# A change to a kernel

A Trainium2 kernel in raw Bass. Each change is traced through the code before it is run; then its result is given, and at the end why.

## The inputs

From the reference program:

~~~python
D_MODEL = 1024
BATCH = 1
SEQ = 512
DEPTH = 2
DEC_BATCH = 8
DEC_SEQ = 8
PAST_LEN = 2048
PAGE_SIZE = 128
HEAD_DIM = 64
MIX_WIDTH = D_MODEL
NSA_HEADS = 8
NSA_KV_HEADS = 2
NSA_GROUP = NSA_HEADS // NSA_KV_HEADS
NSA_WIDTH = NSA_HEADS * HEAD_DIM
KV_W = NSA_KV_HEADS * HEAD_DIM
CONV_CH = MIX_WIDTH - NSA_WIDTH
N_BRANCH = 3
CMP_BLOCK = 32
CMP_STRIDE = 16
CMP_HIDDEN = 128
SEL_BLOCK = 64
N_SELECT = 16
WINDOW = 512
CONV_WIDTH = 31
D_FF = 2816
FFN_CONV_WIDTH = 3
ROPE_THETA = 10000.0
EPS = 1e-6
Q_BLOCK = 128
GATE_COLS = NSA_HEADS * N_BRANCH
IN_COLS = NSA_WIDTH + 6 * KV_W + GATE_COLS + 2 * CONV_CH
kernel_name = "hymba_nsa_conformer_convffn_step"
~~~

The reference program's inputs, by name, type and shape:

~~~text
x_prompt: float32 [1, 512, 1024]
x_sample: float32 [8, 8, 1024]
cache_k_cmp: float32 [2, 160, 128, 2, 64]
cache_v_cmp: float32 [2, 160, 128, 2, 64]
cache_k_slc: float32 [2, 160, 128, 2, 64]
cache_v_slc: float32 [2, 160, 128, 2, 64]
state_k_win: float32 [2, 8, 512, 2, 64]
state_v_win: float32 [2, 8, 512, 2, 64]
state_conv: float32 [2, 8, 30, 512]
state_ffn_conv: float32 [2, 8, 2, 2816]
page_table: int32 [8, 16]
attn_norm: float32 [2, 1024]
w_in: float32 [2, 1024, 2328]
q_norm: float32 [2, 64]
k_norm: float32 [2, 3, 64]
kc_norm: float32 [2, 64]
cmp_pos: float32 [2, 32, 64]
cmp_w1_k: float32 [2, 2048, 128]
cmp_w2_k: float32 [2, 128, 64]
cmp_w1_v: float32 [2, 2048, 128]
cmp_w2_v: float32 [2, 128, 64]
conv_w: float32 [2, 31, 512]
conv_b: float32 [2, 512]
conv_ln_g: float32 [2, 512]
conv_ln_b: float32 [2, 512]
w_out: float32 [2, 1024, 1024]
ffn_norm: float32 [2, 1024]
w_up: float32 [2, 1024, 5632]
ffn_conv_w: float32 [2, 3, 2816]
ffn_conv_b: float32 [2, 2816]
w_down: float32 [2, 2816, 1024]
~~~

## The kernel

This version passes the check below. Parts that the changes do not touch are left out, as marked.

~~~python
from collections import defaultdict
from contextlib import ExitStack
import concourse.bass as bass
import numpy as np
from concourse import mybir
F32 = mybir.dt.float32
BF16 = mybir.dt.bfloat16
I32 = mybir.dt.int32
U32 = mybir.dt.uint32
ALU = mybir.AluOpType
ACT = mybir.ActivationFunctionType
X = mybir.AxisListType.X
ds = bass.ds
P = 128
DM, SEQ, DEPTH, DB, DS, PAST, PAGE = 1024, 512, 2, 8, 8, 2048, 128
HD, NH, NKV, G = 64, 8, 2, 4
CC = 512
DFF = 2816
WIN, CW, FW = 512, 31, 3
# ... lines 20 to 22 left out
SCALE = HD ** -0.5
NEG = -1e30
NS = DB * DS
NT = SEQ + NS
HN = NT // 2
KD = DM // P
CT = CC // P
FT = DFF // P
QKVC = NH * HD + 6 * NKV * HD + 3 * NH
# ... lines 32 to 37 left out
CHUNK = 16
NPAIR = CHUNK // 2
NCS = (PAST - 32) // CHUNK + 1
NCP = (SEQ - 32) // CHUNK + 1
# ... lines 42 to 48 left out
FS0 = FW - 1 + SEQ
FWD = FS0 + DB * FSEG
FO_W = FWD - (FW - 1)
KVB = NH * HD
GB0 = KVB + 6 * P
def host_tables():
    f = np.float32
    half = HD // 2
# ... lines 57 to 65 left out
    causal = np.zeros((P, SEQ), f)
    causal[:, SEQ - P:] = np.where(q[None, :] <= q[:, None], 0, NEG)
    cmpm = np.zeros((P, 4, NCP), f)
    seen = np.ones((P, 4), f)
    for t in range(4):
        end = np.arange(NCP) * CHUNK + 31
        cmpm[:, t] = np.where(end[None, :] <= (t * P + q)[:, None], 0, NEG)
        seen[:, t] = (t * P + q) >= 31
    row = np.arange(P) % DS
# ... lines 75 to 82 left out
    lower = np.tile((np.arange(NCAND)[None, :] < np.arange(NCAND)[:, None]).astype(f).reshape(1, -1), (P, 1))
    rr = np.arange(P)
    grp = ((rr[:, None] // 32 == rr[None, :] // 32) & (rr[:, None] % DS == rr[None, :] % DS)).astype(f)
    sub = (np.arange(P) % (PAGE // CHUNK)).astype(f).reshape(P, 1)
    return {"c_rope": rope, "c_causal": causal, "c_cmpm": cmpm.reshape(P, -1), "c_seen": seen,
# ... lines 88 to 93 stand in the diff
    xT = np.ascontiguousarray(x.T.reshape(KD, P, NT).transpose(1, 0, 2))
    w_in = a["w_in"].reshape(DEPTH, KD, P, -1)
    qkv = w_in[..., :QKVC].reshape(DEPTH, KD, P, NCH, CHW).transpose(0, 3, 2, 1, 4)
    glu = w_in[..., QKVC:].reshape(DEPTH, KD, P, 2, CT, P).transpose(0, 4, 3, 2, 1, 5)
    wo = a["w_out"].reshape(DEPTH, KD, P, KD, P)
    won = a["w_out"][:, :NH * HD].reshape(DEPTH, 2, G, HD, KD, P).transpose(0, 4, 1, 3, 2, 5).reshape(DEPTH, KD, P, G, P)
# ... lines 100 to 111 left out
    rep = np.broadcast_to(rep[:, None], (DEPTH, P, rep.shape[1]))
    w2 = np.concatenate([a["cmp_w2_k"], a["cmp_w2_v"]], 2)
    par = np.concatenate([cols("attn_norm", KD), cols("ffn_norm", KD), conv, pos, ff, rep, w2], 2)
    assert par.shape == (DEPTH, P, PARW)
    hist = np.zeros((DEPTH, P, CT, DB, XSEG), f)
    hist[..., :CW - 1] = a["state_conv"].reshape(DEPTH, DB, CW - 1, CT, P).transpose(0, 4, 3, 1, 2)
    def blocks(name):
        return a[name].reshape(DEPTH, NPOOL, 8, 8, 2, NKV, HD).transpose(0, 1, 4, 6, 2, 3, 5)
    kvc = np.stack([blocks("cache_k_cmp"), blocks("cache_v_cmp")], 5).reshape(DEPTH, NPOOL, P, 256)
    ksT = a["cache_k_slc"].reshape(DEPTH, NPOOL, 8, 16, NKV, HD).transpose(0, 1, 4, 5, 3, 2).reshape(DEPTH, NPOOL, P, P)
    kwT = a["state_k_win"].reshape(DEPTH, DB, P, 4, NKV, HD).transpose(0, 1, 4, 5, 3, 2).reshape(DEPTH, DB, P, WIN)
# ... lines 123 to 128 left out
def build(nc, I, O):
    ctx = ExitStack()
    with ctx:
        def sb(name, shape, dt=F32):
            return ctx.enter_context(nc.sbuf_tensor(name, shape, dt))
        xT = sb("xT", [P, KD, NT])
        catT = sb("catT", [P, KD, NT])
        XC = sb("XC", [P, CT, XW])
        WR = sb("WR", [P, 4, KD, P])
        rA = sb("rA", [P, KD * NT])
        rB = sb("rB", [P, 2 * FT * P])
        rC = sb("rC", [P, FT * NT])
        rD = sb("rD", [P, 8192])
        ident = sb("ident", [P, P])
        ones = sb("ones", [P, P])
        causal = sb("causal", [P, SEQ])
        cmpm = sb("cmpm", [P, 4 * NCP])
        seen = sb("seen", [P, 4])
        winm = sb("winm", [P, WIN])
        newm = sb("newm", [P, DS])
        ov = sb("ov", [P, NCAND])
        lower = sb("lower", [P, NCAND * NCAND], BF16)
        grp = sb("grp", [P, P])
        rope = sb("rope", [P, 5 * HD])
        par = sb("par", [P, PARW])
        posb = sb("posb", [P, 2])
        MS = sb("MS", [P, 5 * 14])
        RS = sb("RS", [P, 5 * 14])
        KM = sb("KM", [P, 4])
        nhalf = sb("nhalf", [P, 14])
# ... lines 159 to 165 stand in the diff
        sub = sb("sub", [P, 1])
        idx = sb("idx", [P, DEPTH * DB], I32)
        pgs = sb("pgs", [1, DB * 16], I32)
        PcT = sb("PcT", [P, P])
        ps = ctx.enter_context(nc.psum_tensor("ps", [P, 8, 512], F32))
        PV, FP = par[:, PV0:FP0], par[:, FP0:GN0]
        Gn, kcg, w2 = par[:, GN0:KG0], par[:, KG0:W20], par[:, W20:PARW]
        hT = rA[:, :].rearrange("p (k n) -> p k n", k=KD)
        WD = rB[:, :].rearrange("p (s n) -> p s n", s=2)
        Z = rC[:, 0:5 * QKVC].rearrange("p (t c) -> p t c", t=5)
        o = 5 * QKVC
        QT = rC[:, o:o + G * NT].rearrange("p (g n) -> p g n", g=G)
        o += G * NT
        KT = rC[:, o:o + 2 * NT].rearrange("p (b n) -> p b n", b=2)
        o += 2 * NT
        lnsq = [rC[:, o + 576 * i:o + 576 * (i + 1)] for i in range(2)]
        lnmu = rC[:, o + 1152:o + 1728]
        lnrs = lnmu
        CX = [[rC[:, a + 254 * i:a + 254 * (i + 1)] for i in range(2)] for a in (o, 5504)]
        CG = [[rC[:, a + 508 + 254 * i:a + 508 + 254 * (i + 1)] for i in range(2)] for a in (o, 5504)]
        o += 1016
        KcT = [rC[:, o + P * i:o + P * (i + 1)] for i in range(5)]
        Vc = [rC[:, o + P * (5 + i):o + P * (6 + i)] for i in range(5)]
        thl = [rC[:, 4096 + 576 * i:4672 + 576 * i] for i in range(2)]
        DG = rD[:, 0:CW * P]
        kvc = [rD[:, 0:4096], WR[:, :, :, :].rearrange("p s k n -> p (s k n)")]
        actT = rC[:, :].rearrange("p (f n) -> p f n", f=FT)
        lowf = catT[:, 0:2, :].rearrange("p k n -> p (k n)")[:, 0:NCAND * NCAND]
# ... lines 194 to 201 stand in the diff
        VN = [[rA[0:DS, 2704 + 512 * q + 256 * e:2960 + 512 * q + 256 * e] for e in range(2)] for q in range(2)]
        osb = rA[:, 3728:3856]
        ksT = [rB[:, 2048 * e:2048 * (e + 1)] for e in range(2)]
        vsl = [rC[:, 2048 * e:2048 * (e + 1)] for e in range(2)]
        PTS = [rB[:, 4096:5632].rearrange("p (k n) -> p k n", k=12), rC[:, 4096:5504].rearrange("p (k n) -> p k n", k=11)]
# ... lines 207 to 213 left out
        upf = [rD[:, 3564 + 576 * i:4140 + 576 * i] for i in range(2)]
        FS = rD[:, 4716:4716 + FT * 18].rearrange("p (f n) -> p f n", f=FT)
        gates_dram = nc.dram_tensor("gates_scratch", (NS, 24), F32, kind="Internal").ap()
        names = ("x_in0 x_in1 x_in2 x_in3 const_in pages_in const_ok idx_made setup par_in hist_in w1_in uc_out "
                 "wr_in0 wr_in1 wr_in2 wr_in3 wd_in0 wd_in1 unit_made z_made z_kept down_made sq_made sq_summed mu_made "
                 "var_made std_made h_made glu_gate glu_done conv_made diag_made pe_conv_made pe_conv_kept mu_taken "
                 "ln_made ln_tanh conv_done head_sq head_ms head_rs qk_done kv_out gates_out gates_in tr_made tr_kept "
                 "posb_made posb_kept kv_in0 kv_in1 xt_tr xt_cp hid_made cmp_in cmp_half cmp_th cmp_g cmp_out kn_sq kn_ms kn_rs kn_made "
                 "kct_made kct_kept vct_kept sc_made masked exped p_ready pt_made pt_kept o_made o_kept ks_in vs_in "
                 "win_in0 win_in1 pv_done qb_made small_made slc_made win_made cmp_max cmp_exp pc_ready pct_made pct_kept w_exped stw_made stw_kept o_ready ot_made "
                 "imp_made w_masked s_masked s_exped st_made st_kept s_kept x_upd ff_kept gb_ready gc_done "
                 "fs_saved ff_tanh act_done gb_zero ff_out y_out bulk_out dve_step").split()
        sh = {n: ctx.enter_context(nc.semaphore(n)) for n in names}
        def counter():
            seen_of = defaultdict(int)
            def count(name, k=1):
                seen_of[name] += k
                return sh[name], seen_of[name]
            return seen_of, count
# ... lines 233 to 238 left out
        def _(sp):
            seen_of, count = counter()
            def ring(s, src):
                seen_of["unit_made"] += 1
                if seen_of["unit_made"] > 4:
                    sp.wait_ge(sh["unit_made"], seen_of["unit_made"] - 4)
                sp.dma_start(flat(WR[:, s]), src).then_inc(sh[f"wr_in{s}"], 16)
            def qkv(l, ch):
                sp.dma_start(WD[:, ch % 2, 0:KD * CHW], I["w_qkv"][l, ch]).then_inc(sh[f"wd_in{ch % 2}"], 16)
# ... lines 248 to 251 left out
            def fetch_cmp(l, b):
                for g, page in enumerate(pages(b)):
                    sp.dma_start(kvc[b % 2][:, 256 * g:256 * (g + 1)],
                                 I["kvc"][l, ds(page, 1)].rearrange("a p e -> (a p) e")).then_inc(sh[f"kv_in{b % 2}"], 16)
            def fetch_window(l, p):
                for e in range(2):
                    sp.dma_start(KwT[p % 2][e], I["kwT"][l, 2 * p + e]).then_inc(sh[f"win_in{p % 2}"], 16)
                    sp.dma_start(vwin[p % 2][e], I["state_v_win"][l, 2 * p + e].rearrange("(p j) h d -> p (j h d)", j=4)).then_inc(sh[f"win_in{p % 2}"], 16)
            def fetch_new(l, p):
                for e in range(2):
                    b = 2 * p + e
                    vn = VN[p % 2][e]
                    sp.dma_start(vn[:, 0:P], O["s_v_slc"][l, b].rearrange("s h d -> s (h d)")).then_inc(sh[f"win_in{p % 2}"], 16)
                    sp.dma_start(vn[:, P:2 * P], O["s_v_win"][l, b, WIN - DS:WIN].rearrange("s h d -> s (h d)")).then_inc(sh[f"win_in{p % 2}"], 16)
            def fetch_keys(l, p):
                for e in range(2):
                    for g, page in enumerate(pages(2 * p + e)):
                        sp.dma_start(ksT[e][:, P * g:P * (g + 1)],
                                     I["ksT"][l, ds(page, 1)].rearrange("a p e -> (a p) e")).then_inc(sh["ks_in"], 16)
            def down(l, m):
                sp.dma_start(WD[:, m % 2], I["w_down"][l, m]).then_inc(sh[f"wd_in{m % 2}"], 16)
            for i in range(4):
                sp.dma_start(xT[:, 2 * i:2 * i + 2, :], I["x"][:, 2 * i:2 * i + 2, :]).then_inc(sh[f"x_in{i}"], 16)
            sp.dma_start(pgs[:, :], I["page_table"].rearrange("b m -> (b m)").rearrange("(a n) -> a n", a=1)).then_inc(sh["pages_in"], 16)
            for l in range(DEPTH):
                for s in range(4):
                    ring(s, I["w_glu"][l, s])
                if l:
                    sp.wait_ge(*count("down_made", KD))
                for ch in range(2):
                    qkv(l, ch)
                if l:
                    sp.wait_ge(*count("ff_out", 16))
                sp.dma_start(rD[:, 4096:8192], I["w1"][l]).then_inc(sh["w1_in"], 16)
                for s in range(4):
                    ring(s, I["w_glu"][l, 4 + s])
                for ch in range(2, NCH):
                    sp.wait_ge(*count("z_made", 5))
                    qkv(l, ch)
                sp.wait_ge(*count("z_made", 10))
                sp.wait_ge(*count("glu_done", CT))
                sp.dma_start(O["uc"][l], XC[:, :, SEQ:XW]).then_inc(sh["uc_out"], 16)
                sp.wait_ge(sh["pages_in"], 16)
                fetch_cmp(l, 1)
                sp.wait_ge(*count("pe_conv_made"))
                fetch_cmp(l, 0)
                fetch_keys(l, 0)
                sp.wait_ge(*count("conv_made", CT - 1))
                sp.wait_ge(*count("uc_out", 16))
                if l + 1 < DEPTH:
                    sp.dma_start(XC[:, :, XS0:XW], I["hist"][l + 1].rearrange("p (c n) -> p c n", c=CT)).then_inc(sh["hist_in"], 16)
                fetch_window(l, 0)
                sp.wait_ge(*count("hid_made", 4))
# ... lines 305 to 311 stand in the diff
                fetch_window(l, 1)
                fetch_new(l, 1)
                for p in range(NPR):
                    sp.wait_ge(*count("slc_made"))
                    if p + 1 < NPR:
                        fetch_keys(l, p + 1)
                        for e in range(2):
                            sp.wait_ge(*count("hid_made", 2))
# ... lines 320 to 324 left out
                    sp.wait_ge(*count("pv_done"))
# ... lines 326 to 334 left out
                if l + 1 < DEPTH:
                    sp.wait_ge(*count("act_done", FT))
                    sp.dma_start(par[:, :], I["par"][l + 1]).then_inc(sh["par_in"], 16)
                for m in range(2, KD):
                    sp.wait_ge(sh["down_made"], l * KD + m - 1)
                    down(l, m)
            for k in range(KD):
                sp.wait_ge(sh["x_upd"], (DEPTH * 2 - 1) * KD + k + 1)
                sp.dma_start(O["y"][:, k, :], xT[:, k, :]).then_inc(sh["y_out"], 16)
            sp.wait_ge(sh["y_out"], 16 * KD)
        @block.gpsimd
        def _(pool):
            seen_of, count = counter()
# ... lines 348 to 358 left out
            def gather_values(l, p):
                for e in range(2):
                    gather(vsl[e], I["cache_v_slc"].rearrange("l n (c j) h d -> (l n c) (j h d)", j=CHUNK), chunks(l, 2 * p + e), "vs_in")
# ... lines 362 to 365 left out
            def layer(l):
# ... lines 367 to 371 left out
                for n, name in enumerate(order):
                    pool.dma_start(O["p_" + name][l].rearrange("a (t p) h d -> p (a t) (h d)", p=P),
                                   Z[:, 0:4, KVB + n * P:KVB + (n + 1) * P]).then_inc(sh["kv_out"], 16)
                for n, name in enumerate(order):
                    src = Z[0:NS, 4, KVB + n * P:KVB + (n + 1) * P]
                    dst = O["s_" + name][l] if n < 4 else O["s_" + name][l, :, WIN - DS:WIN]
                    pool.dma_start(dst.rearrange("b s h d -> b s (h d)"), src).then_inc(sh["kv_out"], 16)
                pool.dma_start(gates_dram, Z[0:NS, 4, GB0:GB0 + 24]).then_inc(sh["gates_out"], 16)
                key_rsqrt(NCP)
# ... lines 381 to 386 left out
                        pool.dma_start(GR[r0:r0 + DS, :].rearrange("i (b r) -> i b r", b=NPR),
                                       gates_dram.rearrange("(b a i) (k r) -> i b a k r", a=2, i=DS, r=3)[:, :, e, hg, :]).then_inc(sh["gates_in"], 16)
                if l == 0:
                    for d, s in (("s_k_win", "state_k_win"), ("s_v_win", "state_v_win")):
# ... lines 391 to 397 stand in the diff
                        key_rsqrt(NCS)
                        key_rsqrt(NCS)
                    pool.wait_ge(*count("pv_done"))
                    if p + 1 < NPR:
# ... lines 402 to 420 left out
        def _(pe):
            mm, tr = pe.matmul, pe.transpose
            seen_of, count = counter()
            pe.wait_ge(sh["const_ok"], 4)
            def square_sum(k, bank, bufs, n):
                pe.wait_ge(*count("sq_made"))
                for hf in range(2):
                    ins = mm(ps[:, bank + hf, 0:HN], ones[:, :], bufs[k % 2][:, hf * HN:(hf + 1) * HN], start=k == 0, stop=k == n - 1)
                ins.then_inc(sh["sq_summed"], 1)
            def unit(w, rhs, bank, K=KD, each=None):
                for k in range(K):
                    if each:
                        pe.wait_ge(*count(each))
                    for hf in range(2):
                        ins = mm(ps[:, bank + hf, 0:HN], w[:, k * P:(k + 1) * P], rhs[:, k, hf * HN:(hf + 1) * HN],
# ... lines 436 to 503 left out
            def sample_second(l, b, n, cg):
                pe.wait_ge(sh["vct_kept" if n else "kct_kept"], NJOB * l + b + 1)
                second(n, NCS, ps[0:NCS, 2 + b % 2 if n else 6, 0:P], sample_pick, cg)
            def keys_T(nb):
                pe.wait_ge(*count("kn_made"))
                tr(ps[:, 6, P:P + nb], KN[0:nb, :], ident[0:nb, 0:nb]).then_inc(sh["kct_made"], 1)
            def prompt_hidden(l):
                for n in range(2):
                    for t in range(4):
                        ins = tr(ps[:, n, t * P:(t + 1) * P], Z[:, t, KVB + n * P:KVB + (n + 1) * P], ident[:, :])
                    ins.then_inc(sh["xt_tr"], 1)
                for n in range(2):
                    pe.wait_ge(*count("xt_cp"))
                    xt = PTX[n].rearrange("p (j h r) -> p j h r", j=NPAIR, h=2)
                    for j in range(16):
                        ins = mm(ps[:, 4 + 3 * n, 0:2 * NCP].rearrange("p (h r) -> p h r", h=2), w1[n][:, j, :],
                                 xt[:, j % NPAIR, :, j // NPAIR:j // NPAIR + NCP], start=j == 0, stop=j == 15)
                    ins.then_inc(sh["hid_made"], 1)
            def hidden(l, b, n):
# ... lines 523 to 526 left out
                for j in range(16):
                    o = n * 16 + (j % NPAIR) * 2
                    rhs = src.rearrange("p (c e) -> p c e", e=32)[:, j // NPAIR:j // NPAIR + NCS, o:o + 2]
                    ins = mm(ps[:, 4 + 3 * n, 0:2 * NCS].rearrange("p (c h) -> p c h", h=2), w1[n][:, j, :], rhs,
                             start=j == 0, stop=j == 15)
                ins.then_inc(sh["hid_made"], 1)
            def compress(l):
# ... lines 534 to 538 left out
                keys_T(NCP)
                sample_second(l, 0, 0, CG[0])
                hidden(l, 1, 0)
                sample_second(l, 0, 1, CG[0])
                hidden(l, 1, 1)
                keys_T(NCS)
                sample_second(l, 1, 0, CG[0])
# ... lines 546 to 599 stand in the diff
                        o, w = ((j * P, P) if j < 16 else (2056 + (j - 16) * P, P) if j < 20
                                else (2048, DS) if j == 20 else (2568, DS) if j == 21 else (2576, NCS))
                        ins = tr(ps[0:w, bank, k * P:(k + 1) * P], S[:, o:o + w], ident[:, :])
                    return ins
                pe.wait_ge(*count("qb_made"))
                for p in range(NPR):
                    ob = [ps[64 * e:64 * (e + 1)] for e in range(2)]
                    q = [QB[:, 2 * p + e, :] for e in range(2)]
                    pe.wait_ge(*count("ks_in", 512))
                    for n in (2, 3, 0, 1):
                        if n == 3:
                            pe.wait_ge(sh["vct_kept"], NJOB * l + 2 * p + 3)
                        if n == 1 and l * NPR + p:
                            pe.wait_ge(sh["s_kept"], l * NPR + p)
                        for e in range(2):
                            ins = mm(ob[e][:, n, :].rearrange("p (t g s) -> p t g s", t=4, g=16), q[e],
# ... lines 616 to 618 left out
                    pe.wait_ge(sh["kct_kept"], NJOB * l + 2 * p + 3)
                    for e in range(2):
                        ins = mm(ob[e][:, 6, :], q[e], KwT[p % 2][e], start=True, stop=True)
                    for n in range(2):
                        for e in range(2):
                            b = 2 * p + e
                            ins = mm(ob[e][:, 7, n * DS:(n + 1) * DS], q[e], KT[:, n, SEQ + b * DS:SEQ + (b + 1) * DS], start=True, stop=True)
                    ins.then_inc(sh["win_made"], 1)
                    for e in range(2):
                        ins = mm(ob[e][:, 5, 16:16 + NCS], q[e], KcT[(2 * p + e) % 4][:, 0:NCS], start=True, stop=True)
# ... lines 629 to 634 left out
                    mm(ps[0:NCS, 5, 256:384], S[:, 2576:2576 + NCS], grp[:, :], start=True, stop=True).then_inc(sh["pct_made"], 1)
                    pe.wait_ge(*count("w_exped"))
                    turn(range(16, 20), 6).then_inc(sh["stw_made"], 1)
                    pe.wait_ge(*count("pct_kept"))
                    mm(ps[:, 5, 384:384 + NCAND], PcT[0:NCS, :], ov[0:NCS, :], start=True, stop=True).then_inc(sh["imp_made"], 1)
# ... lines 640 to 643 left out
                    for n in range(4):
                        turn(range(4 * n, 4 * n + 4), n).then_inc(sh["st_made"], 1)
                    turn(range(20, 23), 5).then_inc(sh["st_made"], 1)
# ... lines 647 to 658 left out
                    pe.wait_ge(*count("vs_in", 32))
                    def weigh(col, j, rows, value, start, stop):
                        for e in range(2):
                            ins = mm(ob[e][:, 0, col:col + P], PTS[j // 12][0:rows, j % 12, 64 * e:64 * (e + 1)], value(e), start=start, stop=stop)
                        return ins
# ... lines 664 to 669 left out
                    weigh(2 * P, 22, NCS, lambda e: Vc[(2 * p + e) % 4][0:NCS, :], True, True).then_inc(sh["pv_done"], 1)
# ... lines 671 to 674 left out
                    tr(ps[:, 1, 0:P], osb, ident[:, :]).then_inc(sh["ot_made"], 1)
                pe.wait_ge(sh["s_kept"], (l + 1) * NPR)
                pe.wait_ge(*count("conv_done", 4))
            def mix(l):
                for n in range(KD):
                    if n >= 3:
                        pe.wait_ge(*count("x_upd"))
                    ring_unit(n, catT, 2 * (n % 3)).then_inc(sh["unit_made"], 1)
# ... lines 683 to 730 left out
        def _(act):
            seen_of, count = counter()
            def copy(out, in_):
                return act.activation(out, in_, ACT.Copy)
# ... lines 735 to 748 left out
            def glu(l):
                for c in range(CT):
# ... lines 751 to 754 left out
                    act.activation(halves(gth[c % 2]), ps[:, b0:b0 + 2, 0:HN], ACT.Tanh, scale=0.5).then_inc(sh["glu_gate"], 1)
                act.wait_ge(*count("glu_done", 2))
            def head_squares(t, m):
# ... lines 758 to 762 left out
                act.activation(SQ[t % 2][0:m, 512:896].rearrange("p (j n) -> p j n", j=3),
                               zt[:, KVB:KVB + 6 * P].rearrange("p (j x n) -> p j x n", j=3, x=2)[:, :, 0, :], ACT.Square).then_inc(sh["head_sq"], 1)
            def middle(l):
                for ch in range(NCH):
                    for t, m in TT:
                        act.wait_ge(*count("z_made"))
                        copy(Z[0:m, t, ch * CHW:(ch + 1) * CHW], ps[0:m, t, 0:CHW]).then_inc(sh["z_kept"], 1)
                act.wait_ge(*count("posb_made"))
                copy(posb[:, :], ps[:, 7, 0:2]).then_inc(sh["posb_kept"], 1)
                act.wait_ge(*count("z_kept", 20))
                wcol = 16 + 34 * (CT - 1)
                for k in range(CW):
                    act.activation(DG[:, k * P:(k + 1) * P], ident[:, :], ACT.Copy, scale=PV[:, wcol + k:wcol + k + 1]).then_inc(sh["diag_made"], 1)
# ... lines 776 to 778 left out
                act.activation(catT[:, KD - 1, 0:SEQ], ps[:, 0, :], ACT.Identity, bias=PV[:, wcol + CW:wcol + CW + 1])
                act.activation(catT[:, KD - 1, SEQ:NT], ps[:, 1, 0:NS], ACT.Identity, bias=PV[:, wcol + CW:wcol + CW + 1]).then_inc(sh["pe_conv_kept"], 1)
                head_squares(*TT[2])
                for c in range(CT):
                    act.wait_ge(*count("mu_taken"))
                    square(c, lnsq, catT[:, CT + c, :])
# ... lines 785 to 789 left out
                for t, m in TT:
                    act.wait_ge(*count("tr_made"))
                    copy(QT[:, :, t * P:t * P + m], ps[:, (2 * t) % 4, 0:G * m].rearrange("p (g n) -> p g n", g=G)).then_inc(sh["tr_kept"], 1)
                    act.wait_ge(*count("tr_made"))
                    copy(KT[:, :, t * P:t * P + m], ps[:, (2 * t + 1) % 4, 0:2 * m].rearrange("p (g n) -> p g n", g=2)).then_inc(sh["tr_kept"], 1)
                for n in range(2):
                    act.wait_ge(*count("xt_tr"))
                    to = PTX[n].rearrange("p (j h r) -> p j h r", j=NPAIR, h=2)
                    of = ps[:, n, :].rearrange("p (r j q) -> p j r q", j=NPAIR, q=2)
                    for q in range(2):
                        for h in range(2):
                            ins = copy(to[HD * q:HD * (q + 1), :, h], of[HD * h:HD * (h + 1), :, :, q])
                    ins.then_inc(sh["xt_cp"], 1)
            def tanhed(cg, nb):
                act.wait_ge(*count("cmp_in"))
                act.activation(cg[:, 0:2 * nb], cg[:, 0:2 * nb], ACT.Tanh, scale=0.7978845608028654).then_inc(sh["cmp_th"], 1)
# ... lines 806 to 808 left out
            def values_kept(nb, to, bank):
                act.wait_ge(*count("cmp_out"))
                copy(to[0:nb, :], ps[0:nb, bank, 0:P]).then_inc(sh["vct_kept"], 1)
            def keys_kept(nb, to):
                act.wait_ge(*count("kct_made"))
                copy(to[:, 0:nb], ps[:, 6, P:P + nb]).then_inc(sh["kct_kept"], 1)
            def compress(l):
                tanhed(CG[0][0], NCP)
                tanhed(CG[0][1], NCP)
                keys_squared(NCP)
                values_kept(NCP, Vc[4], 2)
                tanhed(CG[0][0], NCS)
                keys_kept(NCP, KcT[4])
                tanhed(CG[0][1], NCS)
                keys_squared(NCS)
                values_kept(NCS, Vc[0], 2)
                tanhed(CG[0][0], NCS)
                keys_kept(NCS, KcT[0])
                tanhed(CG[0][1], NCS)
# ... lines 828 to 862 stand in the diff
                    act.wait_ge(*count("ln_made"))
                    if c >= 2:
                        act.wait_ge(*count("conv_done"))
                    act.activation(thl[c % 2], catT[:, CT + c, :], ACT.Tanh, scale=0.5).then_inc(sh["ln_tanh"], 1)
                act.wait_ge(*count("conv_done", 2))
            def decode(l):
                for p in range(NPR):
# ... lines 870 to 873 left out
                    act.activation(sc, ps[:, 5, 16:16 + NCS], ACT.Exp, bias=st[:, 1:2], scale=SCALE, accum_out=st[:, 2:3]).then_inc(sh["cmp_exp"], 1)
                    act.wait_ge(*count("w_masked"))
                    act.activation(S[:, 2056:2576], S[:, 2056:2576], ACT.Exp, bias=st[:, 15:16], scale=SCALE, accum_out=st[:, 17:18]).then_inc(sh["w_exped"], 1)
                    act.wait_ge(*count("pct_made"))
                    copy(PcT[0:NCS, :], ps[0:NCS, 5, 256:384]).then_inc(sh["pct_kept"], 1)
                    act.wait_ge(*count("stw_made"))
                    copy(PTS[1][:, 4:8, :], ps[:, 6, :].rearrange("p (k n) -> p k n", n=P)).then_inc(sh["stw_kept"], 1)
# ... lines 881 to 883 left out
                    act.activation(S[:, 0:2056], S[:, 0:2056], ACT.Exp, bias=st[:, 14:15], scale=SCALE, accum_out=st[:, 16:17]).then_inc(sh["s_exped"], 1)
# ... lines 885 to 887 left out
                    for n in range(4):
                        act.wait_ge(*count("st_made"))
                        copy(PTS[n // 3][:, 4 * n % 12:4 * n % 12 + 4, :], ps[:, n, :].rearrange("p (k n) -> p k n", n=P)).then_inc(sh["st_kept"], 1)
                    act.wait_ge(*count("st_made"))
                    copy(PTS[1][0:DS, 8:10, :], ps[0:DS, 5, 0:2 * P].rearrange("p (k n) -> p k n", n=P))
                    copy(PTS[1][0:NCS, 10, :], ps[0:NCS, 5, 2 * P:3 * P]).then_inc(sh["st_kept"], 1)
                    if more:
                        keys_squared(NCS)
                        values_kept(NCS, Vc[b2 % 4], 2)
                        keys_kept(NCS, KcT[b2 % 4])
                        tanhed(CG[1][1], NCS)
                        keys_squared(NCS)
                        values_kept(NCS, Vc[b2 % 4 + 1], 3)
                        keys_kept(NCS, KcT[b2 % 4 + 1])
                    act.wait_ge(*count("ot_made"))
                    for h in range(2):
                        hp = slice(HD * h, HD * (h + 1))
# ... lines 905 to 907 left out
            def expand(l):
                act.wait_ge(*count("gb_zero"))
                act.wait_ge(*count("unit_made", KD))
                for f in range(FT):
# ... lines 912 to 921 left out
                    copy(seg[:, :, FW - 1:FSEG], ps[:, b0 + 1, SEQ - HN:HN].rearrange("p (b n) -> p b n", b=DB)).then_inc(sh["gb_ready"], 1)
# ... lines 923 to 925 left out
                    copy(halves(upf[f % 2]), ps[:, b0 + 2:b0 + 4, 0:HN]).then_inc(sh["ff_kept"], 1)
                    act.wait_ge(*count("gc_done"))
                    act.activation(thf[f % 2][:, 0:FO_W], gcf[f % 2][:, 0:FO_W], ACT.Tanh, scale=0.5).then_inc(sh["ff_tanh"], 1)
# ... lines 929 to 953 left out
        def _(dve):
            tt, ts, stt = dve.tensor_tensor, dve.tensor_scalar, dve.scalar_tensor_tensor
            seen_of, count = counter()
# ... lines 957 to 959 left out
            def setup():
                dve.wait_ge(sh["const_in"], 16 * 12)
                dve.wait_ge(sh["const_ok"], 4)
                ts(idx[:, 0:DB], pgi[:, :], float(PAGE // CHUNK), sub[:, 0:1], ALU.mult, ALU.add).then_inc(sh["setup"], 1)
# ... lines 964 to 966 left out
                ts(idx[:, DB:2 * DB], idx[:, 0:DB], float(NPOOL * PAGE // CHUNK), None, ALU.add).then_inc(sh["idx_made"], 1)
            def rstd(bank, width, out):
                ts(halves(out), ps[:, bank:bank + 2, 0:HN], 1.0 / width, EPS, ALU.mult, ALU.add).then_inc(sh["var_made"], 1)
# ... lines 970 to 976 left out
            def glu(l):
                dve.wait_ge(*count("hist_in", 16))
                for c in range(CT):
# ... lines 980 to 986 left out
                    tt(xc[:, XS0:XW].rearrange("p (b n) -> p b n", b=DB)[:, :, CW - 1:XSEG],
                       gth[q][:, SEQ:NT].rearrange("p (b n) -> p b n", b=DB),
                       ps[:, b0 + 1, SEQ - HN:HN].rearrange("p (b n) -> p b n", b=DB), ALU.mult).then_inc(sh["glu_done"], 1)
            def convolve(l):
                dve.wait_ge(*count("glu_done", CT))
                for c in range(CT - 1):
# ... lines 993 to 995 left out
                    for k in range(CW):
                        w = PV[:, 16 + 34 * c + k:17 + 34 * c + k]
                        if k == 0:
                            bias = PV[:, 16 + 34 * c + CW:17 + 34 * c + CW]
# ... lines 1000 to 1007 left out
            def head_means(t):
# ... lines 1009 to 1012 left out
                ts(ms, ms, 1.0 / HD, EPS, ALU.mult, ALU.add).then_inc(sh["head_ms"], 1)
# ... lines 1014 to 1047 left out
            def heads_and_ln(l):
# ... lines 1049 to 1055 left out
                for c in range(CT):
                    tt(catT[:, CT + c, :], catT[:, CT + c, :], lnmu, ALU.subtract).then_inc(sh["mu_taken"], 1)
# ... lines 1058 to 1064 left out
                for c in range(CT):
                    y = catT[:, CT + c, :]
                    step(tt(y, y, lnrs, ALU.mult))
                    ts(y, y, PV[:, 16 + 34 * c + 32:16 + 34 * c + 33], PV[:, 16 + 34 * c + 33:16 + 34 * c + 34], ALU.mult, ALU.add).then_inc(sh["ln_made"], 1)
            def gelu_in(n, nb, s):
                dve.wait_ge(*count("hid_made"))
                x, g = CX[s][n][:, 0:2 * nb], CG[s][n][:, 0:2 * nb]
                step(ts(x, ps[:, 4 + 3 * n, 0:2 * nb], posb[:, n:n + 1], None, ALU.add))
# ... lines 1073 to 1075 left out
                ts(x, x, 0.5, None, ALU.mult).then_inc(sh["cmp_half"], 1)
# ... lines 1077 to 1081 left out
            def key_means(nb):
                dve.wait_ge(*count("kn_sq"))
                step(dve.tensor_reduce(KM[0:nb, 0:2], KN[0:nb, :].rearrange("p (h d) -> p h d", h=2), X, ALU.add))
                ts(KM[0:nb, 0:2], KM[0:nb, 0:2], 1.0 / HD, EPS, ALU.mult, ALU.add).then_inc(sh["kn_ms"], 1)
            def key_norm(nb):
                kn = KN[0:nb, :].rearrange("p (h d) -> p h d", h=2)
                dve.wait_ge(*count("kn_rs"))
                step(tt(kn, ps[0:nb, 6, 0:P].rearrange("p (h d) -> p h d", h=2), KM[0:nb, 2:4].unsqueeze(2).to_broadcast([nb, 2, HD]), ALU.mult))
                tt(kn, kn, kcg[0:nb, :].unsqueeze(1).to_broadcast([nb, 2, HD]), ALU.mult).then_inc(sh["kn_made"], 1)
            def compress(l):
                gelu_in(0, NCP, 0)
                gelu_in(1, NCP, 0)
                gelu_out(0, NCP, 0)
                gelu_out(1, NCP, 0)
                key_means(NCP)
                key_norm(NCP)
                for b in range(2):
                    for n in range(2):
                        dve.wait_ge(sh["cmp_out"], 2 * (NJOB * l + b) + n + 1)
                        gelu_in(n, NCS, 0)
                        gelu_out(n, NCS, 0)
                    key_means(NCS)
# ... lines 1104 to 1140 stand in the diff
                    dve.wait_ge(*count("ln_tanh"))
                    step(ts(thl[c % 2], thl[c % 2], 0.5, 0.5, ALU.mult, ALU.add))
                    tt(y, y, thl[c % 2], ALU.mult).then_inc(sh["conv_done"], 1)
            def decode(l):
                s = st
# ... lines 1146 to 1149 left out
                for h in range(2):
                    hp = slice(HD * h, HD * (h + 1))
                    for g in range(G):
                        ins = dve.tensor_copy(QB[hp, :, 32 * h + 8 * g:32 * h + 8 * g + 8],
                                              QT[hp, g, SEQ:NT].rearrange("p (b i) -> p b i", b=DB))
                ins.then_inc(sh["qb_made"], 1)
                dve.wait_ge(*count("gates_in", 256))
                for p in range(NPR):
# ... lines 1158 to 1165 left out
                    ts(s[:, 1:2], s[:, 0:1], -SCALE, None, ALU.mult).then_inc(sh["cmp_max"], 1)
                    step(dve.tensor_reduce(s[:, 13:14], s[:, 9:11], X, ALU.max))
                    ts(s[:, 15:16], s[:, 13:14], -SCALE, None, ALU.mult).then_inc(sh["w_masked"], 1)
                    dve.wait_ge(*count("cmp_exp"))
                    step(ts(s[:, 3:4], s[:, 2:3], 1e-30, None, ALU.max))
                    step(dve.reciprocal(s[:, 3:4], s[:, 3:4]))
                    ts(sc, sc, s[:, 3:4], None, ALU.mult).then_inc(sh["pc_ready"], 1)
# ... lines 1173 to 1196 left out
                    ts(s[:, 14:15], s[:, 12:13], -SCALE, None, ALU.mult).then_inc(sh["s_masked"], 1)
# ... lines 1198 to 1225 left out
            def expand(l):
                seen_of["unit_made"] += 2 * FT
                for f in range(FT):
# ... lines 1229 to 1241 left out
                    stt(af[:, SEQ:NT].rearrange("p (b n) -> p b n", b=DB), seg, 0.5,
                        up[:, SEQ:NT].rearrange("p (b n) -> p b n", b=DB), ALU.mult, ALU.mult).then_inc(sh["act_done"], 1)
# ... lines 1244 to 1273 left out
    arrays, I, O = {}, {}, {}
# ... lines 1275 to 1279 left out
        I[name] = nc.dram_tensor("in_" + name, a.shape, mybir.dt.from_np(a.dtype), kind="ExternalInput").ap()
    for name, shape in OUTS:
# ... lines 1282 to 1294 left out
~~~

## The check

Each version is built for the chip and then run in the instruction-level simulator with its race detector on. The run must end, and the outputs must be finite and agree with the reference within bounds. A version can fail by a data race, a semaphore race, a deadlock, NaN or inf, wrong values, a read of memory that it has not written, or a refusal by the build. The simulator fills memory that was never written with NaN and refuses most reads of bytes that still belong to an earlier tile.

## Change 1, to the kernel above

~~~diff
--- before.py
+++ after.py
@@ -88,6 +88,7 @@
             "c_ident": np.eye(P, dtype=f), "c_winm": winm, "c_newm": newm, "c_ov": ov, "c_lower": lower, "c_sub": sub, "c_grp": grp}
 PV0, FP0, GN0, KG0, W20, PARW = 0, 168, 608, 864, 928, 1056
 TAIL = XW - XS0
+BANKS = [3, 3, 5, 5]
 def host_layouts(a):
     f = np.float32
     x = np.concatenate([a["x_prompt"][0], a["x_sample"].reshape(NS, DM)], 0)
@@ -159,7 +160,7 @@
         KN = sb("KN", [P, P])
         QB = sb("QB", [P, DB, 64])
         GR = sb("GR", [P, NPR * 3])
-        st = sb("st", [P, 2 * 16])
+        st = sb("st", [P, 48])
         MX = sb("MX", [P, P + 64])
         impv = sb("impv", [P, 2 * NCAND])
         pgi = sb("pgi", [P, DB], I32)
@@ -194,8 +195,11 @@
         SQ = [rA[:, 896 * i:896 * (i + 1)] for i in range(2)]
         R1, R2 = rA[:, 1792:2688], rA[:, 2688:3584]
         PTX = [rA[:, 3584 + 512 * i:4096 + 512 * i] for i in range(2)]
-        PB = [rA[:, 1056 * i:1056 * (i + 1)] for i in range(2)]
-        PT = [rA[:, 2112 + 1152 * i:2112 + 1152 * (i + 1)].rearrange("p (k n) -> p k n", k=9) for i in range(2)]
+        PB = [[rA[:, 512 * i:512 * (i + 1)] for i in range(4)], [Z[:, i, 0:512] for i in range(4)]]
+        PC = [rA[:, 2048 + 32 * i:2048 + 32 * i + NCP] for i in range(4)]
+        PT = [[a.rearrange("p (k n) -> p k n", n=P) for a in b] for b in (
+              [rA[:, 2176 + 512 * i:2688 + 512 * i] for i in range(4)] + [rA[:, 4224:4480]],
+              [rB[:, 4096 + 512 * i:4608 + 512 * i] for i in range(3)] + [rC[:, 9976:10488], rC[:, 10488:10744]])]
         S = rA[:, 0:2704]
         KwT = [[XC[:, e, CW - 1:XS0] for e in range(2)], [rC[:, 6520 + WIN * e:6520 + WIN * (e + 1)] for e in range(2)]]
         vwin = [[XC[:, 2 + e, CW - 1:XS0] for e in range(2)], [rC[:, 7544 + WIN * e:7544 + WIN * (e + 1)] for e in range(2)]]
@@ -305,7 +309,7 @@
                 fetch_cmp(l, 2)
                 sp.wait_ge(*count("hid_made", 2))
                 fetch_cmp(l, 3)
-                sp.wait_ge(*count("o_kept", 32))
+                sp.wait_ge(*count("o_kept", 16))
                 sp.wait_ge(*count("kv_out", 16 * 12))
                 fetch_new(l, 0)
                 sp.wait_ge(*count("qb_made"))
@@ -391,7 +395,7 @@
                         pool.dma_start(O[d].rearrange("l b w h d -> (l b) (w h d)")[:, 0:(WIN - DS) * P],
                                        I[s].rearrange("l b w h d -> (l b) (w h d)")[:, DS * P:WIN * P]).then_inc(sh["bulk_out"], 16)
                 pool.wait_ge(*count("kv_out", 16 * 12))
-                pool.wait_ge(*count("o_kept", 32))
+                pool.wait_ge(*count("o_kept", 16))
                 gather_values(l, 0)
                 for p in range(NPR):
                     if p + 1 < NPR:
@@ -546,54 +550,65 @@
                 sample_second(l, 1, 1, CG[0])
                 pe.wait_ge(sh["vct_kept"], NJOB * l + 3)
             def prompt(l):
-                def scores(u):
-                    g, h, t = u // 8, u // 4 % 2, u % 4
-                    if u >= 1:
-                        pe.wait_ge(*count("masked"))
+                def scores(v):
+                    g, t = v // 4, v % 4
+                    if v:
+                        pe.wait_ge(*count("masked", 2))
                     n = (t + 1) * P
-                    hp = slice(HD * h, HD * (h + 1))
-                    q = QT[hp, g, t * P:(t + 1) * P]
-                    mm(ps[:, u % 2, 0:n], q, KT[hp, 0, 0:n], start=True, stop=True)
-                    mm(ps[:, 2 + u % 2, 0:n], q, KT[hp, 1, 0:n], start=True, stop=True)
-                    mm(ps[:, 4, 64 * (u % 2):64 * (u % 2) + NCP], q, KcT[4][hp, 0:NCP], start=True, stop=True).then_inc(sh["sc_made"], 1)
-                def turn_p(u):
-                    t = u % 4
-                    pb = PB[u % 2]
-                    pe.wait_ge(*count("p_ready"))
-                    for e, (o, cnt) in enumerate(((0, t + 1), (512, t + 1), (1024, 1))):
-                        seen_of["pt_kept"] += 1
-                        if seen_of["pt_kept"] > 2:
-                            pe.wait_ge(sh["pt_kept"], seen_of["pt_kept"] - 2)
-                        for k in range(cnt):
-                            w = P if e < 2 else NCP
-                            ins = tr(ps[0:w, 6 + (3 * u + e) % 2, k * P:(k + 1) * P], pb[:, o + k * P:o + k * P + w], ident[:, :])
-                        ins.then_inc(sh["pt_made"], 1)
-                def weigh(u, base):
-                    t = u % 4
-                    pt = PT[u % 2]
-                    pe.wait_ge(sh["pt_kept"], base + 3 * u + 3)
-                    seen_of["o_kept"] += 1
-                    if seen_of["o_kept"] > 1:
-                        pe.wait_ge(sh["o_kept"], seen_of["o_kept"] - 1)
-                    out = ps[:, 5, (u % 2) * P:(u % 2 + 1) * P]
-                    for k in range(t + 1):
-                        mm(out, Z[:, k, KVB + 3 * P:KVB + 4 * P], pt[:, k, :], start=k == 0, stop=False)
-                        mm(out, Z[:, k, KVB + 5 * P:KVB + 6 * P], pt[:, 4 + k, :], start=False, stop=False)
-                    mm(out, Vc[4][0:NCP, :], pt[0:NCP, 8, :], start=False, stop=True).then_inc(sh["o_made"], 1)
-                base = seen_of["pt_kept"]
+                    hp = [slice(HD * h, HD * (h + 1)) for h in range(2)]
+                    q = [QT[hp[h], g, t * P:(t + 1) * P] for h in range(2)]
+                    for e in range(2):
+                        for h in range(2):
+                            mm(ps[:, 2 * e + h, 0:n], q[h], KT[hp[h], e, 0:n], start=True, stop=True)
+                    for h in range(2):
+                        ins = mm(ps[:, 4, 64 * h:64 * h + NCP], q[h], KcT[4][hp[h], 0:NCP], start=True, stop=True)
+                    ins.then_inc(sh["sc_made"], 1)
+                def next_bank():
+                    seen_of["pt_kept"] += 1
+                    if seen_of["pt_kept"] > 2:
+                        pe.wait_ge(sh["pt_kept"], seen_of["pt_kept"] - 2)
+                    return 6 + seen_of["pt_kept"] % 2
+                def turn(v):
+                    t, pb = v % 4, PB[v % 2]
+                    for h in range(2):
+                        pe.wait_ge(*count("p_ready"))
+                        tiles = [(e, k) for e in range(2) for k in range(t + 1)]
+                        for i in range(0, len(tiles), 4):
+                            bank = next_bank()
+                            for j, (e, k) in enumerate(tiles[i:i + 4]):
+                                ins = tr(ps[:, bank, j * P:(j + 1) * P], pb[2 * h + e][:, k * P:(k + 1) * P], ident[:, :])
+                            ins.then_inc(sh["pt_made"], 1)
+                    bank = next_bank()
+                    for h in range(2):
+                        ins = tr(ps[0:NCP, bank, h * P:(h + 1) * P], PC[2 * (v % 2) + h], ident[:, :])
+                    ins.then_inc(sh["pt_made"], 1)
+                def weigh(v):
+                    t, pt = v % 4, PT[v % 2]
+                    pe.wait_ge(sh["pt_kept"], seen_of["pt_kept"])
+                    if v:
+                        pe.wait_ge(*count("o_kept"))
+                    out = [ps[HD * h:HD * (h + 1), 5, 0:P] for h in range(2)]
+                    for e in range(2):
+                        for k in range(t + 1):
+                            j = e * (t + 1) + k
+                            for h in range(2):
+                                c = KVB + (3 + 2 * e) * P + HD * h
+                                mm(out[h], Z[:, k, c:c + HD], pt[2 * h + j // 4][:, j % 4, :], start=j == 0, stop=False)
+                    for h in range(2):
+                        ins = mm(out[h], Vc[4][0:NCP, HD * h:HD * (h + 1)], pt[4][0:NCP, h, :], start=False, stop=True)
+                    ins.then_inc(sh["o_made"], 1)
                 scores(0)
-                scores(1)
                 keys_T(NCS)
                 pe.wait_ge(sh["kct_kept"], NJOB * l + 3)
-                for u in range(32):
-                    turn_p(u)
-                    if u:
-                        weigh(u - 1, base)
-                    if u + 2 < 32:
-                        scores(u + 2)
-                weigh(31, base)
-                pe.wait_ge(*count("masked"))
-                pe.wait_ge(sh["o_kept"], seen_of["o_kept"])
+                for v in range(16):
+                    if v < 15:
+                        scores(v + 1)
+                    if v:
+                        weigh(v - 1)
+                    turn(v)
+                weigh(15)
+                pe.wait_ge(*count("masked", 2))
+                pe.wait_ge(*count("o_kept"))
             def decode(l):
                 def turn(tiles, bank):
                     for k, j in enumerate(tiles):
@@ -828,35 +843,40 @@
                 keys_squared(NCS)
                 values_kept(NCS, Vc[1], 3)
             def prompt(l):
-                def exps(u):
-                    t = u % 4
+                def exps(v, h):
+                    t, c = v % 4, 12 * (2 * (v % 2) + h)
                     act.wait_ge(*count("masked"))
-                    c = 16 * (u % 2)
-                    for e, (o, w) in enumerate(((1024, NCP), (0, (t + 1) * P), (512, (t + 1) * P))):
-                        pb = PB[u % 2][:, o:o + w]
-                        ins = act.activation(pb, pb, ACT.Exp, bias=st[:, c + 3 + e:c + 4 + e], scale=SCALE,
+                    n = (t + 1) * P
+                    pb = PB[v % 2]
+                    for e, p in enumerate((PC[2 * (v % 2) + h], pb[2 * h][:, 0:n], pb[2 * h + 1][:, 0:n])):
+                        ins = act.activation(p, p, ACT.Exp, bias=st[:, c + 3 + e:c + 4 + e], scale=SCALE,
                                              accum_out=st[:, c + 6 + e:c + 7 + e])
                     ins.then_inc(sh["exped"], 1)
-                def turned_p(u):
-                    t = u % 4
-                    for e, (o, cnt, w) in enumerate(((0, t + 1, P), (4, t + 1, P), (8, 1, NCP))):
-                        act.wait_ge(*count("pt_made"))
-                        copy(PT[u % 2][0:w, o:o + cnt, :],
-                             ps[0:w, 6 + (3 * u + e) % 2, 0:cnt * P].rearrange("p (k n) -> p k n", n=P)).then_inc(sh["pt_kept"], 1)
-                def out_kept(u):
-                    g, h, t = u // 8, u // 4 % 2, u % 4
+                def bank_kept(to, w):
+                    act.wait_ge(*count("pt_made"))
+                    seen_of["pt_kept"] += 1
+                    k = to.shape[1]
+                    copy(to, ps[0:w, 6 + seen_of["pt_kept"] % 2, 0:k * P].rearrange("p (k n) -> p k n", n=P)).then_inc(sh["pt_kept"], 1)
+                def turned_p(v, h):
+                    n = 2 * (v % 4 + 1)
+                    for i in range(0, n, 4):
+                        bank_kept(PT[v % 2][2 * h + i // 4][:, 0:min(4, n - i), :], P)
+                def out_kept(v):
+                    g, t = v // 4, v % 4
                     act.wait_ge(*count("o_made"))
-                    hp = slice(HD * h, HD * (h + 1))
-                    copy(catT[hp, g, t * P:(t + 1) * P], ps[hp, 5, (u % 2) * P:(u % 2 + 1) * P]).then_inc(sh["o_kept"], 1)
-                exps(0)
+                    copy(catT[:, g, t * P:(t + 1) * P], ps[:, 5, 0:P]).then_inc(sh["o_kept"], 1)
+                exps(0, 0)
                 keys_kept(NCS, KcT[1])
-                for u in range(32):
-                    turned_p(u)
-                    if u < 31:
-                        exps(u + 1)
-                    if u:
-                        out_kept(u - 1)
-                out_kept(31)
+                exps(0, 1)
+                for v in range(16):
+                    if v:
+                        out_kept(v - 1)
+                    for h in range(2):
+                        turned_p(v, h)
+                        if v < 15:
+                            exps(v + 1, h)
+                    bank_kept(PT[v % 2][4][0:NCP], NCP)
+                out_kept(15)
                 act.wait_ge(*count("kv_out", 16 * 12))
                 act.wait_ge(*count("gates_out", 16))
                 for c in range(CT):
@@ -1104,37 +1124,40 @@
                     if b == 0:
                         key_norm(NCS)
             def prompt(l):
-                def mask(u):
-                    t, c, pb = u % 4, 16 * (u % 2), PB[u % 2]
-                    dve.wait_ge(*count("sc_made"))
-                    seen_of["pt_made"] += 3
-                    if seen_of["pt_made"] > 6:
-                        dve.wait_ge(sh["pt_made"], seen_of["pt_made"] - 6)
+                def mask(v, h):
+                    t, c, pb = v % 4, 12 * (2 * (v % 2) + h), PB[v % 2]
+                    if h == 0:
+                        dve.wait_ge(*count("sc_made"))
+                        if v >= 2:
+                            dve.wait_ge(*count("pt_made", BANKS[(v - 2) % 4]))
                     n = (t + 1) * P
-                    dve.tensor_tensor_reduce(pb[:, 1024:1024 + NCP], ps[:, 4, 64 * (u % 2):64 * (u % 2) + NCP], cmpm[:, t * NCP:(t + 1) * NCP],
+                    dve.tensor_tensor_reduce(PC[2 * (v % 2) + h], ps[:, 4, 64 * h:64 * h + NCP], cmpm[:, t * NCP:(t + 1) * NCP],
                                              1.0, -3.0e38, ALU.add, ALU.max, st[:, c:c + 1])
                     for e in range(2):
-                        ins = dve.tensor_tensor_reduce(pb[:, 512 * e:512 * e + n], ps[:, 2 * e + u % 2, 0:n], causal[:, SEQ - n:SEQ],
+                        ins = dve.tensor_tensor_reduce(pb[2 * h + e][:, 0:n], ps[:, 2 * e + h, 0:n], causal[:, SEQ - n:SEQ],
                                                        1.0, -3.0e38, ALU.add, ALU.max, st[:, c + 1 + e:c + 2 + e])
                     step(ins)
                     ts(st[:, c + 3:c + 6], st[:, c:c + 3], -SCALE, None, ALU.mult).then_inc(sh["masked"], 1)
-                def weight(u):
-                    g, h, t, c, pb = u // 8, u // 4 % 2, u % 4, 16 * (u % 2), PB[u % 2]
+                def weight(v, h):
+                    g, t, c, pb = v // 4, v % 4, 12 * (2 * (v % 2) + h), PB[v % 2]
                     dve.wait_ge(*count("exped"))
                     r = st[:, c + 6:c + 9]
                     step(ts(r, r, 1e-30, None, ALU.max))
                     step(dve.reciprocal(r, r))
                     step(tt(r, r, Z[:, t, GB0 + 12 * h + 3 * g:GB0 + 12 * h + 3 * g + 3], ALU.mult))
                     n = (t + 1) * P
-                    for e, (o, w) in enumerate(((1024, NCP), (0, n), (512, n))):
-                        ins = ts(pb[:, o:o + w], pb[:, o:o + w], st[:, c + 6 + e:c + 7 + e], None, ALU.mult)
+                    for e, p in enumerate((PC[2 * (v % 2) + h], pb[2 * h][:, 0:n], pb[2 * h + 1][:, 0:n])):
+                        ins = ts(p, p, st[:, c + 6 + e:c + 7 + e], None, ALU.mult)
                     ins.then_inc(sh["p_ready"], 1)
-                mask(0)
+                mask(0, 0)
                 key_norm(NCS)
-                for u in range(32):
-                    weight(u)
-                    if u < 31:
-                        mask(u + 1)
+                mask(0, 1)
+                for v in range(16):
+                    for h in range(2):
+                        weight(v, h)
+                        if v < 15:
+                            mask(v + 1, h)
+                count("pt_made", BANKS[2] + BANKS[3])
                 dve.wait_ge(*count("ln_made", 4))
                 for c in range(CT):
                     y = catT[:, CT + c, :]
~~~

### Trace

1. The hunks in order.
- `BANKS = [3, 3, 5, 5]` is added: transpose banks per step, by `t`.
- `st` grows from 32 to 48 columns.
- `PB` becomes two sets of four 512-wide slots (rA[0:2048] and `Z[:, i, 0:512]`). `PC` is four slots at rA 2048. `PT[0]` lies in rA 2176–4480, and `PT[1]` in rB 4096–5632 plus rC 9976–10744.
- The SP and Pool waits on `o_kept` go from 32 to 16.
- PE `prompt`: 16 steps of two heads. Scores use banks 0–4, output bank 5, transposes banks 6 and 7.
- ACT `prompt`: `exps(v, h)`, `bank_kept`, and one 128-partition `out_kept`.
- DVE `prompt`: `mask(v, h)`, `weight(v, h)` and the new `pt_made` waits.

2. Space. `st` grows by 64 bytes per partition. The big buffers come to 191,200 bytes: xT, catT and rA at 18,432 each, XC 13,536 (row 542+304), WR 16,384, rB 22,528, rC 50,688, rD 32,768. The small ones add about 19.6 KB, giving roughly 210,800 against about 212,800. NCAND is not printed (about 33 assumed), so the last few hundred bytes are not exact, but 64 more is not what decides it.

3. Slot bounds. rA has 4608 columns and `PT[0][4]` ends at 4480. `PC` ends at 2048+96+31 = 2175, below 2176. rB has 5632, where the third slot ends exactly. rC has 12672. Slot widths 512 and 256 give k = 4 and 2.

4. Does `Z[:, i, 0:512]` hold live data? These are query columns; K, V and gates begin at `KVB` = 512, so the `kv_out` DMAs and `weigh` read other columns. The query columns are last needed to form QT. `mask(1, 0)` waits for `sc_made` of `scores(1)`, which itself reads QT. `thl[0]` at rC 4096 overlaps slot 3 (3912–4424), but ACT writes it only after `out_kept(15)`, whose `o_made` follows `turn(15)` on PE. Nothing live is lost.

5. Does `PT[1]` hit anything? With o = 6520+2304+1152 = 9976, rC 9976–10744 covers `CX[0]`, `CG[0][0]` and a few columns of `CG[0][1]`. Their last reader is `sample_second(l, 1, 1, CG[0])`, followed by `pe.wait_ge(sh["vct_kept"], NJOB * l + 3)`. ACT writes `PT[1]` only at v = 1, after PE has gone on. KcT starts at 10992. In rB, `ksT` occupies 0–4096, and the qkv weights were consumed before Z existed. Old contents are dead by then.

6. Bank counts. `turn(v)` has 2(t+1) tiles per head: 2, 4, 6, 8, hence 1, 1, 2, 2 banks; doubled plus one for `PC` gives 3, 3, 5, 5. A layer totals 64. PE's first `next_bank` has count 1, bank 7; ACT's first `bank_kept` also counts 1, bank 7. Both go head 0, head 1, PC. 64 is even, and neither side resets the counter, so layer 1 agrees too.

7. DVE's `pt_made`. At v = 2 it waits 3 (turn 0), at v = 3 it waits 6, at v = 15 all of turn 13. The tail adds 10 for turns 14 and 15. Before `mask(v, 0)` overwrites `PB[v % 2]`, `turn(v-2)` has therefore finished; head 1 follows in DVE order.

8. Could the engines wait in a circle? Start: PE `scores(0)`; DVE `mask(0,0)`, `key_norm`, `mask(0,1)`; PE `keys_T`; ACT `exps(0,0)`, `keys_kept`, `exps(0,1)`. PE then meets `kct_kept`. `scores(1)` waits masked 2, already given. `turn(0)` waits p_ready from `weight(0,0)`, needing exped 1.
Middle, v = 5: PE `scores(6)` needs masked 12, which are `mask(5,0)` and `mask(5,1)`, issued by DVE in its trip 4. Those need `sc_made` 6 (PE trip 4, ahead of `turn(4)`) and `turn(3)`. `weigh(4)` needs ACT's trip-4 copies, and ACT's interleaved `exps(5, h)` need those same masks. `out_kept(4)` then feeds `weigh(5)`.
Last: no `scores(16)`; PE takes the final two masks, 32, and `o_kept` 16. No cycle appears.

9. Is reuse of `PT` and bank 5 ordered? ACT in trip v first waits `o_made` of v-1, hence after `weigh(v-2)` read `PT[v % 2]`. `weigh(v)` for v ≥ 1 waits one more `o_kept`, 15 by v = 15, then 16 at the end. SP and Pool waiting for 16 per layer agree; the DMA into VN and the gather over Z come after `weigh(15)`.

10. `st` columns: bases 0, 12, 24, 36, each using nine, ending at 44. `mask(v, h)` reuses a base after `weight(v-2, h)` took `exped`. Ordered both ways.

11. Arithmetic. Tile index j = e(t+1)+k is the same in `turn` and `weigh`; `pt[2*h + j//4]` matches `PT[...][2*h + i//4]`. Bank 2e+h feeds `pb[2*h+e]`. Gate order cmp, slc, win matches `PC`, `pb[2h]`, `pb[2h+1]`. The output slice `ps[64h:64h+64, 5]` has values `c = KVB + (3 + 2*e)*P + HD*h`; the joined copy gives the same catT placement as before.

12. Do the interleaved groups in bank 5 clear each other? The Trainium skill's PSUM page makes the zero region the bank times the quadrants written; head 0 writes partitions 0–63, head 1 64–127. The two starts touch different quadrants, so both sums survive.

13. Bank 4 is the awkward spot. `mm(ps[:, 4, 64 * h:...], q[h], KcT[4][hp[h], ...])` runs h = 0 from rows 0–63, then h = 1 from rows 64–127, into the same bank and quadrants with no wait between. The same page says different row tiles may not access one bank at once and that this raises a collision. The columns (0–30, 64–94) are disjoint, and both instructions sit on one in-order PE queue. Banks 0–3 are separate per (e, h). On silicon this is a hazard; whether the check detects a TensorE pair on disjoint bytes is not stated.

14. Bank entry: bank 3 held `Vc[1]`'s result, released by `vct_kept`; bank 6 by `kct_kept`; `scores` rewrites 0–4 only after both masks. PE and ACT alternate between 6 and 7 under `pt_kept` minus 2.

15. Weighing: counts, slots and wait chains close, and the values agree. The riskiest new access is the bank 4 pair of step 13; byte-wise it closes by disjoint columns, but a bank-level check on row tiles would flag it as a conflict. Unprinted lines could also hold an old `o_kept` total. The forecast is a pass, with the bank conflict as the main doubt.

Verdict before the run: it passes the check (chance of passing: 70 in 100).

### Result

The version failed with a data race.

~~~text
PsumBankConflict: PSUM bank conflict (core 0): PE WRITE(ps) and the earlier PE WRITE(ps) both use PSUM bank 4, partitions 0-31, and nothing orders them: the earlier instruction is PE instruction #567 and engine PE is only synchronized with PE instructions through #562. PSUM collision: two Tensor Engine matmuls from different row tiles (stationary operands at SBUF partitions 0 and 64, tiling mode 64x128) write the same PSUM bank quadrant (partitions 0-127 and 0-127) without ordering. The PE array runs different row tiles of one tiling mode concurrently; on trn2 this is NRT error 1004 (PSUM_COLLISION) at 4 or more fp32 columns per matmul and silently wrong sums at 1-2 columns.
Prior Instruction I-5626 :  PE Matmult out=[dt.float32@ps_set+2048:[[4096, 128], [1, 31]]] in=[dt.float32@rC_set+11504:[[12672, 64], [1, 31]], dt.float32@rC_set+6520:[[12672, 64], [1, 128]]] start_tensor_calc=True stop_tensor_calc=True tile_size=(64, 128) tile_position=(0, 0) 
Current Instruction I-5627 :  PE Matmult out=[dt.float32@ps_set+2112:[[4096, 128], [1, 31]]] in=[dt.float32@rC_set+822512:[[12672, 64], [1, 31]], dt.float32@rC_set+817528:[[12672, 64], [1, 128]]] start_tensor_calc=True stop_tensor_calc=True tile_size=(64, 128) tile_position=(64, 0)  update:S[sc_made]++1
~~~

## Trying a fix

Step 13 found this fault. The two bank 4 writes, `ps_set+2048` and `ps_set+2112`, are its h = 0 and h = 1 products, at tile positions (0, 0) and (64, 0). A repair can make the second wait for the first's completion; splitting banks would need a free bank.

~~~diff
--- before.py
+++ after.py
@@ -227,5 +227,5 @@
                  "win_in0 win_in1 pv_done qb_made small_made slc_made win_made cmp_max cmp_exp pc_ready pct_made pct_kept w_exped stw_made stw_kept o_ready ot_made "
                  "imp_made w_masked s_masked s_exped st_made st_kept s_kept x_upd ff_kept gb_ready gc_done "
-                 "fs_saved ff_tanh act_done gb_zero ff_out y_out bulk_out dve_step").split()
+                 "fs_saved ff_tanh act_done gb_zero ff_out y_out bulk_out dve_step cq_made").split()
         sh = {n: ctx.enter_context(nc.semaphore(n)) for n in names}
         def counter():
@@ -558,10 +558,10 @@
                     hp = [slice(HD * h, HD * (h + 1)) for h in range(2)]
                     q = [QT[hp[h], g, t * P:(t + 1) * P] for h in range(2)]
+                    mm(ps[:, 4, 0:NCP], q[0], KcT[4][hp[0], 0:NCP], start=True, stop=True).then_inc(sh["cq_made"], 1)
                     for e in range(2):
                         for h in range(2):
                             mm(ps[:, 2 * e + h, 0:n], q[h], KT[hp[h], e, 0:n], start=True, stop=True)
-                    for h in range(2):
-                        ins = mm(ps[:, 4, 64 * h:64 * h + NCP], q[h], KcT[4][hp[h], 0:NCP], start=True, stop=True)
-                    ins.then_inc(sh["sc_made"], 1)
+                    pe.wait_ge(*count("cq_made"))
+                    mm(ps[:, 4, 64:64 + NCP], q[1], KcT[4][hp[1], 0:NCP], start=True, stop=True).then_inc(sh["sc_made"], 1)
                 def next_bank():
                     seen_of["pt_kept"] += 1
~~~

Head 1's bank 4 product now starts only after head 0's has completed, while banks 0 to 3 each keep one row tile. `sc_made` still rises once per step, on the last product, so DVE's counts stand. The awaited product is queued before its wait, so no circle forms. The risks are the total of semaphores, one more than before, and some second fault in the new buffers that this one hid. Chance of passing: 82 in 100.

The patched version passed the check.

The run confirms that waiting on `cq_made` before head 1's bank 4 product orders the pair, and that no second fault blocked the check; the patched version was not run on a chip. It is a cure, because the second product is issued after the first has completed. It gives up the overlap of those two products, once per step; the two-head steps, buffers and counts of the change remain.

## Why change 1 failed

The deciding rule stands in the message and on the Trainium skill's PSUM page: different row tiles of one tiling mode must not write one bank × quadrant together. A product's row tile follows from the partition at which its operands start, 0 for `hp[0]` and 64 for `hp[1]`.

Before the change each `scores(u)` wrote bank 4 for one head only, and `pe.wait_ge(*count("masked"))` separated it from the next. At 31 columns both sources give error 1004, so a run of the failing version on the chip would be expected to end with that error.

The trace in hindsight. Step 13 found the pair and the right rule, then did not let the rule decide. It called this "a hazard" on silicon, said that detection "is not stated", and step 15 closed it "byte-wise" by disjoint columns. Disjoint columns are no defence: the PSUM page states the conflict by bank × quadrant and tells the author to guard by that, not by address. The "one in-order PE queue" does not help either, since the TensorE page has matmuls of different row groups running concurrently although they start and complete in order. The check counts a PSUM bank conflict among data races, so a rule already cited, with an unguarded pair, should have decided the forecast.

Step 12 holds for a different case: bank 5's two heads are column tiles in different quadrants, and the patched version keeps that code.

To carry over. When a change puts matmuls of different row tiles of one tiling mode next to each other (here two heads' products, with operands starting at partitions 0 and 64), check that their outputs share no PSUM bank × 32-partition quadrant or that a wait for the first one's completion or an explicit drain lies between them. Disjoint columns and one PE queue do not order them.
